# A change to a kernel

A Trainium2 kernel in Tile. Each change is traced through the code before it is run; then its result is given, and at the end why.

## The inputs

From the reference program:

~~~python
D_MODEL = 1024
BATCH = 1
SEQ = 512
DEPTH = 2
CHUNK = 64
N_A_LAYERS = DEPTH // 2
N_B_LAYERS = DEPTH - N_A_LAYERS
A_WIDTH = 2 * D_MODEL
A_GROUP_LEN = 128
A_HEAD_CH = 128
A_HEADS = A_WIDTH // A_HEAD_CH
B_HEAD_DIM = 64
B_HEADS = D_MODEL // B_HEAD_DIM
B_WIDTH = B_HEADS * B_HEAD_DIM
B_PREV_CHUNKS = 8
B_BAND = (B_PREV_CHUNKS + 1) * CHUNK
B_LEFT_PAD = B_PREV_CHUNKS * CHUNK
REL_CLIP = 256
N_REL = 2 * REL_CLIP + 1
EPS = 1e-6
NEG_INF = -1e30
DEPTH_2 = 1
HG_HEADS = 8
HG_DIM = 128
HG_WIDTH = HG_HEADS * HG_DIM
HG_CHUNK = 32
MLA_HEADS = 8
QK_NOPE = 128
QK_ROPE = 64
QK_DIM = QK_NOPE + QK_ROPE
V_DIM = 128
Q_LORA = 3 * D_MODEL // 8
KV_LORA = D_MODEL // 4
MLA_WIDTH = MLA_HEADS * V_DIM
Q_BLOCK = 128
ROPE_THETA = 10000.0
N_BRANCH = 2
IN_SPLITS = (HG_WIDTH, HG_WIDTH, HG_WIDTH, HG_WIDTH,
             Q_LORA, KV_LORA, QK_ROPE, MLA_WIDTH,
             N_BRANCH * D_MODEL)
IN_COLS = sum(IN_SPLITS)
_drawn_inputs = setup_inputs
def setup_inputs(seed=0):
    out = dict(first_inputs(seed))
    for name, value in second_inputs(seed + 1).items():
        if name != "x":
            out[name + "_2"] = value
    return out
def setup_inputs(seed=0):
    import zlib
    import numpy as np
    out = dict(_drawn_inputs(seed))
    spreads = {}
    factors = {'a_norm_g': 3.305,
     'a_ln_g': 8.0,
     'a_ln_b': 8.0,
     'kv_norm_g': 8.0,
     'b_norm_g': 8.0,
     'final_norm_g': 2.71,
     'norm_g_2': 5.962,
     'b_gate_2': 8.0,
     'lb_logits_2': 8.0,
     'hg_norm_g_2': 28.646,
     'q_a_g_2': 8.0,
     'kv_a_g_2': 8.0,
     'final_norm_g_2': 7.745}
    for name, (base, spread) in spreads.items():
        noise = np.random.default_rng([zlib.crc32(name.encode()), seed]).standard_normal(out[name].shape)
        drawn = base * np.exp(spread * noise) if base else spread * noise
        out[name] = __import__('jax').numpy.asarray(drawn.astype(out[name].dtype))
    for name, factor in factors.items():
        out[name] = (out[name] * factor).astype(out[name].dtype)
    return out
~~~

## The kernel

This version passes the check below. Parts that the changes do not touch are left out, as marked.

~~~python
from contextlib import ExitStack
import concourse.bass as bass
import concourse.tile as tile
from concourse import mybir
from concourse._compat import with_exitstack
F32 = mybir.dt.float32
F32R = mybir.dt.float32r
U32 = mybir.dt.uint32
ACTF = mybir.ActivationFunctionType
ALU = mybir.AluOpType
AX = mybir.AxisListType
S = 512
D = 1024
EPS = 1e-6
NEG = -1e30
GAIN_COLS = {"a": 0, "kv": 8, "b": 16, "f": 24, "n2": 32, "f2": 40, "bg": 48, "lb": 64, "hg": 80, "qa": 81, "kva": 84}
N_GAIN = 86
HANK = 639
FILL = [("cq", 0), ("cq", 1), ("cq", 2), ("ckv", 0), ("ckv", 1), ("kr", 0), ("g0", 0), ("g0", 1)]
def chunk_order():
    o = []
    o += [("av", g, j) for g in range(4) for j in range(4)]
    for h in range(9):
        o += [("au", h), ("az", h)]
    o += [("ao", 0, m) for m in range(8)]
    for h in range(9, 16):
        o += [("au", h), ("az", h)]
    o += [("ao", 1, m) for m in range(8)]
    o += [("bv", g, j) for g in range(2) for j in range(4)]
    o += [("bk", m) for m in range(8)]
    o += [("bq", g, j) for g in range(2) for j in range(4)]
    o += [("bz", m) for m in range(8)]
    o += [("bo", m) for m in range(8)]
    o += [("hi", g, j) for g in range(2) for j in range(4)]
    o += [("hz", g, j) for g in range(2) for j in range(4)]
    for h in range(8):
        o += [("hf", h), ("hq", h), FILL[h]]
    o += [("g0", m) for m in range(2, 8)]
    o += [("pa", m) for m in range(4)]
    o += [("vm", 0), ("vm", 1), ("qr", 0), ("qr", 1)]
    o += [("pa", m) for m in range(4, 8)]
    o += [("kn", 0), ("qn", 0), ("mz", 0), ("qn", 1), ("mz", 1), ("mz", 2)]
    o += [("kn", 1), ("qn", 2), ("mz", 3), ("mz", 4), ("qn", 3), ("mz", 5), ("mz", 6), ("mz", 7)]
    o += [("g1", m) for m in range(4)]
    for m in range(4):
        o += [("pb", m), ("g1", m + 4)]
    o += [("pb", m) for m in range(4, 8)]
    o += [("wo", g, j) for g in range(2) for j in range(4)]
    return o
ORDER = chunk_order()
WIDTH = {"qn": 768, "qr": 768}
@with_exitstack
def kernel_body(ctx: ExitStack, tc: tile.TileContext, wall, x_t, gains, ln_gb, ws_t, b_s, hank, c_mats,
                          c_scan, c_hgmask, c_causal, c_cos, c_sin, f2, out):
    nc = tc.nc
    ctx.enter_context(tc.manual_schedule())
    wp = ctx.enter_context(tc.tile_pool(name="wp", bufs=3))
    cp = ctx.enter_context(tc.tile_pool(name="cp", bufs=1))
    up = ctx.enter_context(tc.tile_pool(name="up", bufs=80))
    sp = ctx.enter_context(tc.tile_pool(name="sp", bufs=24))
    dp = ctx.enter_context(tc.tile_pool(name="dp", bufs=4))
    pp = ctx.enter_context(tc.tile_pool(name="pp", bufs=8, space=bass.MemoryType.PSUM))
    dr = ctx.enter_context(tc.tile_pool(name="dr", bufs=1, space=bass.MemoryType.DRAM))
    def U(dt=F32):
        return up.tile([128, S], dt, tag="u", name="u")
    fixed = {}
    def P(k=None):
        if k in fixed:
            return fixed[k]
        return pp.tile([128, S], F32, tag="p", name="p")
    def fix():
        fixed.update({k: P() for k in ("s0", "s1", "st", "t0", "t1", "av", "z0", "z1")})
    def Sm(n=4):
        return sp.tile([128, 16], F32, tag="s", name="s")[:, 0:n]
    def Dt():
        return dp.tile([128, 128], F32, tag="d", name="d")
    def mm(o, l, r, start, stop):
        nc.tensor.matmul(o, l, r, start=start, stop=stop)
    def tsl(t):
        return slice(t * 128, t * 128 + 128)
    act = nc.scalar.activation
    vec = nc.vector
    def tt(o, a, b, op):
        vec.tensor_tensor(o, a, b, op)
    def ts(o, a, s1, op0, s2=None, op1=None):
        if op1 is None:
            vec.tensor_scalar(o, a, s1, None, op0)
        else:
            vec.tensor_scalar(o, a, s1, s2, op0, op1)
    def stt(o, a, s, b, op0, op1):
        vec.scalar_tensor_tensor(o, a, s, b, op0, op1)
    def copy_a(o, a, scale=1.0):
        act(o, a, ACTF.Copy, scale=scale)
    def copy_v(o, a, scale=None):
        if scale is None:
            vec.tensor_copy(o, a)
        else:
            ts(o, a, scale, ALU.mult)
    bg = []
    def pump(n=1):
        for _ in range(n):
            if bg:
                bg.pop(0)()
    def drain():
        while bg:
            bg.pop(0)()
    class Weights:
        def __init__(self):
            self.i = 0
            self.nd = 0
            self.ns = 0
            self.raw = {}
            self.hl = {}
        def load(self):
            i = self.nd
            if i >= len(ORDER):
                return
            n = WIDTH.get(ORDER[i][0], 1024)
            r = wp.tile([128, 1024], F32, tag="raw", name="raw", bufs=3)
            if i == 0:
                nc.sync.dma_start(r[:, 0:512], wall[i, :, 0:512])
                nc.scalar.dma_start(r[:, 512:1024], wall[i, :, 512:1024])
            else:
# ... lines 124 to 126 left out
        def split(self, mid=None):
            i = self.ns
            if i >= len(ORDER):
                return
            while self.nd <= i:
                self.load()
            r, n = self.raw.pop(i)
            h = wp.tile([128, 1024], F32R, tag="wh", name="wh")
            l = wp.tile([128, 1024], F32R, tag="wl", name="wl")
            for a, b in ((0, 512), (512, 1024)) if i == 0 else ((0, n),):
                copy_a(h[:, a:b], r[:, a:b])
                tt(l[:, a:b], r[:, a:b], h[:, a:b], ALU.subtract)
                if mid is not None and a == 0:
                    mid()
            self.hl[i] = (h, l)
            self.ns += 1
        def next(self, key):
            i = self.i
            assert ORDER[i] == key, (i, ORDER[i], key)
            while self.ns <= i + 2 and self.ns < len(ORDER):
                self.split()
            while self.nd <= i + 4 and self.nd < len(ORDER):
                self.load()
            self.i += 1
            pump()
            return self.hl.pop(i)
    W = Weights()
    cm = cp.tile([128, 384], F32, name="cm")
    ident, flip, ones = cm[:, 0:128], cm[:, 128:256], cm[:, 256:384]
    gt = cp.tile([128, N_GAIN], F32, name="gt")
    mhalf = cp.tile([128, 16], F32, name="mhalf")
    def gain(name, m):
        c = GAIN_COLS[name] + m
        return gt[:, c:c + 1]
    nc.sync.dma_start(gt, gains)
    nc.gpsimd.memset(mhalf, -0.5)
    warm = U()
    vec.memset(warm, 0.0)
    copy_a(mhalf[:, 8:9], mhalf[:, 0:1])
    warm_ps = P()
    for _ in range(3):
        mm(warm_ps, warm[:, 0:128], warm, True, True)
    def fm_mm(ps, h, l, xs, w_of, kts, first, last):
        n = len(kts)
        for a, kt in enumerate(kts):
            mm(ps, w_of(h, kt), xs[kt][0], first and a == 0, False)
            mm(ps, w_of(l, kt), xs[kt][0], False, False)
        for a, kt in enumerate(kts):
            mm(ps, w_of(h, kt), xs[kt][1], False, last and a == n - 1)
    def w8(t, kt):
        return t[:, kt * 128:kt * 128 + 128]
    def fm(key, xs):
        h, l = W.next(key)
        ps = P()
        fm_mm(ps, h, l, xs, w8, range(8), True, True)
        return ps
    def fm_late(keys, xs, late=1, mid=None):
        hs = []
        pss = []
        for key in keys:
            h, l = W.next(key)
            ps = P()
            fm_mm(ps, h, l, xs, w8, range(8 - late), True, False)
            if mid is not None:
                mid()
                mid = None
            hs.append((h, l))
            pss.append(ps)
        for (h, l), ps in zip(hs, pss):
            fm_mm(ps, h, l, xs, w8, range(8 - late, 8), False, True)
        return pss
    def tm(name, g, xs, hooks=()):
        pss = [P() for _ in range(4)]
        for j in range(4):
            if j < len(hooks):
                hooks[j]()
            h, l = W.next((name, g, j))
            its = [(i, t) for i in range(2) for t in range(4)]
            if j == 3 and g:
                its = [(i, t) for t in range(4) for i in range(2)]
            for i, t in its:
                kt = 2 * j + i
                wh, wl = h[:, i * 512:i * 512 + 512], l[:, i * 512:i * 512 + 512]
                mm(pss[t], xs[kt][0][:, tsl(t)], wh, kt == 0, False)
                mm(pss[t], xs[kt][0][:, tsl(t)], wl, False, False)
                mm(pss[t], xs[kt][1][:, tsl(t)], wh, False, kt == 7)
        return pss
    class Stats:
        def __init__(self):
            self.acc = None
        def add(self, x, scale=1.0):
            sq = U()
            act(sq, x, ACTF.Square, scale=scale)
            if self.acc is None:
                self.acc = sq
            else:
                nc.gpsimd.tensor_tensor(self.acc, self.acc, sq, ALU.add)
        def add_all(self, xs):
            sq = [U() for _ in xs]
            for o, x in zip(sq, xs):
                act(o, x, ACTF.Square)
            for i in (1, 2, 3):
                nc.gpsimd.tensor_tensor(sq[0], sq[0], sq[i], ALU.add)
            for i in (5, 6, 7, 0):
                tt(sq[4], sq[4], sq[i], ALU.add)
            self.acc = sq[4]
        def cols(self):
            ps = P()
            for t in range(4):
                mm(ps[:, t:t + 1], self.acc[:, tsl(t)], ones[:, 0:1], True, True)
            self.acc = None
            return ps[:, 0:4]
    def rs_col(ms_src, n):
        ms, r = Sm(), Sm()
        ts(ms, ms_src, 1.0 / n, ALU.mult, EPS, ALU.add)
        nc.gpsimd.tensor_tensor(r, ms, mhalf[:, 0:4], ALU.pow)
        return r
    def bcast(rc):
        ps = P()
        for t in range(4):
            dg = Dt()
            ts(dg, ident, rc[:, t:t + 1], ALU.mult)
            mm(ps[:, tsl(t)], ones, dg, True, True)
        o = U()
        copy_a(o, ps)
        return o
    def split_scaled(x, g):
        h, l = U(F32R), U(F32R)
        copy_a(h, x, g)
        stt(l, x, g, h, ALU.mult, ALU.subtract)
        return h, l
    def split_plain(x):
        h, l = U(F32R), U(F32R)
        copy_a(h, x)
        tt(l, x, h, ALU.subtract)
        return h, l
    def normed(x, g, rbc):
        tmp = U()
        stt(tmp, x, g, rbc, ALU.mult, ALU.mult)
        return split_plain(tmp)
    def normed_bg(dst, xs, gs, rbc, per=1):
        tmps = {}
        hs = {}
        def step(i):
            if i < len(xs):
                tmps[i] = U()
                stt(tmps[i], xs[i], gs[i], rbc[0], ALU.mult, ALU.mult)
                hs[i] = U(F32R)
                copy_a(hs[i], tmps[i])
            if i > 0:
                l = U(F32R)
                tt(l, tmps.pop(i - 1), hs[i - 1], ALU.subtract)
                dst.append((hs[i - 1], l))
        n = len(xs) + 1
        for i0 in range(0, n, per):
            bg.append(lambda i0=i0: [step(i) for i in range(i0, min(n, i0 + per))])
    def norm_hooks(stats, box, pre=None):
        def h1():
            box["col"] = (pre or (lambda: rs_col(stats.cols(), D)))()
        def h2():
            box["bc"] = [bcast(box["col"])]
        return h1, h2
    X = []
    XS = []
# ... lines 291 to 298 left out
    def load_mix(i):
        b = U()
        nc.gpsimd.dma_start(b, bass.AP(b_s.tensor, b_s.offset + i * 512, [[0, 128], [1, 512]]))
        bs_t.append(b)
        w = U()
        nc.gpsimd.dma_start(w, ws_t[:, i * 512:i * 512 + 512])
        nc.gpsimd.memset(w.rearrange("p (h t) -> p h t", t=128)[64:128, :, 0:64], 0.0)
        ws_tiles.append(w)
# ... lines 307 to 315 left out
    V = [[None] * 4 for _ in range(4)]
    stats = [cp.tile([128, 24], F32, name=f"bn{t}") for t in range(4)]
    rbox = {}
    XN = []
    def nop():
        pass
    h1, h2 = norm_hooks(st, rbox)
    for g in range(4):
        pss = tm("av", g, XS, ((nop, nop, nop, h1), (nop, h2), (), ())[g])
# ... lines 325 to 343 left out
    def ln_group(g):
        gb, bb = U(), U()
        nc.gpsimd.dma_start(gb, bass.AP(ln_gb.tensor, ln_gb.offset + g * 512, [[0, 128], [1, 512]]))
        nc.gpsimd.dma_start(bb, bass.AP(ln_gb.tensor, ln_gb.offset + 2048 + g * 512, [[0, 128], [1, 512]]))
        def step(t):
            v = V[t][g]
            stt(v, v, mu[t][:, 0:1], gb, ALU.subtract, ALU.mult)
            stt(v, v, lrs[:, t:t + 1], bb, ALU.mult, ALU.add)
        for t in range(4):
            bg.append(lambda t=t: step(t))
    def gm_uz(h):
        ps = fm(("au", h), XN)
        u = U()
        act(u, ps, ACTF.Gelu_apprx_tanh)
        ps = fm(("az", h), XN)
        th, sz = U(), U()
        act(th, ps, ACTF.Tanh, scale=0.5)
        stt(sz, th, 1.0, ps, ALU.add, ALU.mult)
        return u, sz
    def gm_mix(h, u, sz):
        ps = P()
        g, o = h // 4, (h % 4) * 128
        for t in range(4):
            mm(ps[:, tsl(t)], V[t][g][:, o:o + 128], ws_tiles[g][:, o:o + 128], True, True)
        m = U()
        tt(m.rearrange("p (g t) -> p g t", t=128), ps.rearrange("p (g t) -> p g t", t=128),
           bs_t[g][:, o:o + 128].unsqueeze(1).broadcast_to((128, 4, 128)), ALU.add)
        stt(m, m, 0.5, u, ALU.mult, ALU.mult)
        tt(m, m, sz, ALU.mult)
        return split_plain(m)
    ln_group(0)
    pend = None
    Y = []
    X1 = [None] * 8
    for h in range(16):
        if h == 9:
# ... lines 380 to 383 left out
            Y = []
# ... lines 385 to 393 left out
    XK = []
    def a_fin(m, ps):
        tt(X[m], X[m], ps, ALU.add)
        XK.append(split_scaled(X[m], gain("kv", m)))
        stB.add(X[m])
    for m, ps in enumerate(fm_late([("ao", 1, 0), ("ao", 1, 1)], Y)):
        a_fin(m, ps)
    for m in range(2, 8):
        a_fin(m, fm(("ao", 1, m), Y))
    del Y, V
    VB = [[None] * 2 for _ in range(4)]
    XB = []
    for g in range(2):
        pss = tm("bv", g, XK, (nop,) + norm_hooks(stB, rbox) if g == 0 else ())
        if g == 0:
            r1 = rbox["col"]
            r1b = rbox["bc"][0]
            normed_bg(XB, X, [gain("b", kt) for kt in range(8)], [r1b])
        for t in range(4):
            v = U()
            copy_a(v, pss[t], r1[:, t:t + 1])
            VB[t][g] = v
    K = []
    for m in range(8):
        ps = fm(("bk", m), XK)
        k = U()
        tt(k, ps, r1b, ALU.mult)
        K.append(k)
    del XK
    def stack_hl(src, ro, eng):
        o = U(F32R)
        b = 64 - ro
        copy_a(o[ro:ro + 64, 128:512], src[ro:ro + 64, 128:512])
        eng.tensor_tensor(o[b:b + 64, 128:512], src[ro:ro + 64, 128:512], o[ro:ro + 64, 128:512], ALU.subtract)
        return o
    KD, KQ = {}, {}
    def b_dup(h):
        if h < 16:
            src = K[h // 2][64 * (h % 2):64 * (h % 2) + 64, :]
            kd = U()
            nc.sync.dma_start(kd[0:64, :], src)
            nc.sync.dma_start(kd[64:128, :], src)
            KD[h] = kd
    def q_stack(h):
        if h < 16:
            KQ[h] = (stack_hl(Q[h // 2], 64 * (h % 2), nc.gpsimd),) + KQ[h]
    def b_stack(h):
        if h < 16:
            kd = KD[h]
            kh, kl = U(F32R), U(F32R)
            copy_a(kh, kd)
            nc.gpsimd.tensor_tensor(kl, kd, kh, ALU.subtract)
            KQ[h] = kh, kl
    for h in range(3):
        b_dup(h)
    b_stack(0)
    b_stack(1)
    QT = [[None] * 2 for _ in range(4)]
    for g in range(2):
        pss = tm("bq", g, XB)
        for t in range(4):
            q = U()
            (copy_a if t % 2 else copy_v)(q, pss[t], 0.125)
            QT[t][g] = q
    def b_q(m):
        ps = P()
        for t in range(4):
            nc.tensor.transpose(ps[:, tsl(t)], QT[t][m // 4][:, (m % 4) * 128:(m % 4) * 128 + 128], flip)
        q = U()
        (copy_a if m % 2 else copy_v)(q, ps)
        return q
    Q = {}
    def softmax_max(get_in0, get_in1, scale):
        pr = [U(), U(), U()]
        def view(i):
            return (pr[1][:, 384:512], pr[2][:, 0:256], pr[1][:, 0:384], pr[0])[i]
        mx, nm, sm = Sm(), Sm(), Sm()
        for i in (3, 2, 0, 1):
            vec.tensor_tensor_reduce(view(i), get_in0(i), get_in1(i), 1.0, -3e38, ALU.add, ALU.max, mx[:, i:i + 1])
        ts(nm, mx, -scale, ALU.mult)
        return view, nm, sm
    def softmax_exp(view, nm, sm, scale):
        for i in (3, 2, 0, 1):
            act(view(i), view(i), ACTF.Exp, bias=nm[:, i:i + 1], scale=scale, accum_out=sm[:, i:i + 1])
    def softmax_norm(view, nm, sm):
        rs = Sm()
        vec.reciprocal(rs, sm)
        for i in (3, 2, 0, 1):
            ts(view(i), view(i), rs[:, i:i + 1], ALU.mult)
    def score_banks():
        b = [P("s0"), P("s1"), P("st")]
        return lambda i: (b[1][:, 384:512], b[2][:, 256:512], b[1][:, 0:384], b[0])[i]
    def transpose_probs(view, perm):
        b = [P("t0"), P("t1"), P("st")]
        spots = [b[0], b[1][:, 0:384], b[2][:, 0:256], b[1][:, 384:512]]
        for i in (3, 2, 0, 1):
            for kb in range(i + 1):
                nc.tensor.transpose(spots[kb][:, tsl(i - kb)], view(i)[:, tsl(kb)], perm)
        return b
    def evac_probs(b):
        o = [U(), U(), U()]
        copy_a(o[0], b[0])
        vec.tensor_copy(o[1], b[1])
        copy_a(o[2][:, 0:256], b[2][:, 0:256])
        return [o[0], o[1][:, 0:384], o[2][:, 0:256], o[1][:, 384:512]]
    def b_bias(h):
        hb = U()
        nc.sync.dma_start(hb, bass.AP(hank.tensor, hank.offset + h * HANK, [[1, 128], [1, 512]]))
        nc.gpsimd.memset(hb[64:128, 448:512], NEG)
        return hb
    bias_t = {0: b_bias(0), 1: b_bias(1)}
    def b_scores(h):
        m, ro = h // 2, 64 * (h % 2)
        sc = score_banks()
        kd, (qs, kh, kl) = KD.pop(h), KQ.pop(h)
        for i in (3, 2, 0, 1):
            n = 128 * (i + 1)
            if i:
                mm(sc(i), qs[:, tsl(i)], kh[:, 0:n], True, False)
                mm(sc(i), qs[:, tsl(i)], kl[:, 0:n], False, True)
            else:
                mm(sc(i), Q[m][ro:ro + 64, tsl(i)], kd[ro:ro + 64, 0:n], True, True)
        return sc
    def b_soft(h, sc):
        hb = bias_t.pop(h)
        if h + 2 < 16:
            bias_t[h + 2] = b_bias(h + 2)
        return softmax_max(sc, lambda i: hb[:, 384 - 128 * i:512], 1.0)
    def b_av(m, pts):
        ps = P("av")
        for kb in range(4):
            for hh in range(2):
                h = 2 * m + hh
                mm(ps[64 * hh:64 * hh + 64, kb * 128:512], VB[kb][h // 8][:, (h % 8) * 64:(h % 8) * 64 + 64],
                   pts[hh][kb], kb == 0, kb == 3)
        return ps
    def silu2(ps):
        th, sz = U(), U()
        act(th, ps, ACTF.Tanh, scale=0.5)
        stt(sz, th, 1.0, ps, ALU.add, ALU.mult)
        return sz
    def gated(ps, sz):
        y = U()
        stt(y, ps, 0.5, sz, ALU.mult, ALU.mult)
        h, l = U(F32R), U(F32R)
        copy_a(h, y)
        nc.gpsimd.tensor_tensor(l, y, h, ALU.subtract)
        return h, l
    YB = []
    SZ = {}
    PT = {}
    zst = {}
    def z_half(h):
        m = h // 2
        wh, wl, ps = zst[m]
        kts = range(4 * (h % 2), 4 * (h % 2) + 4)
        fm_mm(ps, wh, wl, XB, w8, kts, h % 2 == 0, h % 2 == 1)
    Q[0] = b_q(0)
    q_stack(0)
    q_stack(1)
    for m in range(1, 8):
        Q[m] = b_q(m)
    fix()
    zst[0] = W.next(("bz", 0)) + (P("z0"),)
    z_half(0)
    prev = b_soft(0, b_scores(0))
    softmax_exp(*prev, 1.0)
    softmax_norm(*prev)
    for h in range(16):
        cur = prev
        more, m, mp = h + 1 < 16, h // 2, h // 2 - 1
        av = h % 2 == 0 and h >= 2
        if h:
            z_half(h)
        b_stack(h + 2)
        if more:
            nsc = b_scores(h + 1)
        tb = transpose_probs(cur[0], flip)
        b_dup(h + 3)
        if more:
            prev = b_soft(h + 1, nsc)
        if h % 2:
            SZ[m] = silu2(zst.pop(m)[2])
        if av:
            avp = b_av(mp, (PT.pop(h - 2), PT.pop(h - 1)))
        if h % 2 and more:
            zst[m + 1] = W.next(("bz", m + 1)) + (P(("z0", "z1")[(m + 1) % 2]),)
        q_stack(h + 2)
        PT[h] = evac_probs(tb)
        if more:
            softmax_exp(*prev, 1.0)
        if av:
            YB.append(gated(avp, SZ.pop(mp)))
        if more:
            softmax_norm(*prev)
    fixed.clear()
    gn = Sm(8)
    tt(gn, gt[:, 24:32], gt[:, 32:40], ALU.mult)
    st1, st2 = Stats(), Stats()
    XO = []
    def b_fin(m, ps):
        tt(X[m], X[m], ps, ALU.add)
        XO.append(split_scaled(X[m], gn[:, m:m + 1]))
        st1.add(X[m])
        st2.add(X[m], gain("f", m))
    def last_pair():
        YB.append(gated(b_av(7, (PT.pop(14), PT.pop(15))), SZ.pop(7)))
    for m, ps in enumerate(fm_late([("bo", 0), ("bo", 1)], YB, mid=last_pair)):
        b_fin(m, ps)
    del XB, K, Q, QT, VB
    for m in range(2, 8):
        b_fin(m, fm(("bo", m), YB))
    del YB
    def res_scales():
        r3 = rs_col(st1.cols(), D)
        ms2 = st2.cols()
        a, b = Sm(), Sm()
        tt(a, r3, r3, ALU.mult)
        tt(b, a, ms2, ALU.mult)
        r4 = rs_col(b, D)
        rr = Sm()
        tt(rr, r3, r4, ALU.mult)
        rbox["r3"] = r3
        return rr
    VH = [[None] * 2 for _ in range(4)]
    XN = []
    x3d = dr.tile([128, 4, 1024], F32, name="x3d")
    for g in range(2):
        def h3():
            rbox["r3b"] = [bcast(rbox["r3"])]
        pss = tm("hi", g, XO, (nop,) + norm_hooks(None, rbox, res_scales) + (h3,) if g == 0 else ())
        if g == 0:
            rr = rbox["col"]
            normed_bg(XN, X, [gn[:, kt:kt + 1] for kt in range(8)], rbox["bc"], 3)
        for t in range(4):
            v = U()
            copy_a(v, pss[t], rr[:, t:t + 1])
            VH[t][g] = v
    del XO
    def spill(t):
        o = [U(), U()]
        for g in range(2):
            ps = P()
            for i in range(4):
                nc.tensor.transpose(ps[:, tsl(i)], X3[4 * g + i][:, tsl(t)], ident)
            copy_a(o[g], ps)
            nc.gpsimd.dma_start(x3d[:, t, g * 512:g * 512 + 512], o[g])
        if t == 3:
            X3.clear()
    def make_x3(i):
        for kt in (2 * i, 2 * i + 1):
            x3 = U()
            stt(x3, X[kt], gain("f", kt), rbox["r3b"][0], ALU.mult, ALU.mult)
            X3.append(x3)
    X3 = []
    for i in range(4):
        bg.append(lambda i=i: make_x3(i))
    for t in range(4):
        bg.append(lambda t=t: spill(t))
    lbw = [Sm(8) for _ in range(4)]
    mx8, l0, l1 = Sm(8), gt[:, 64:72], gt[:, 72:80]
    tt(mx8, l0, l1, ALU.max)
    tt(lbw[0], l0, mx8, ALU.subtract)
    tt(lbw[1], l1, mx8, ALU.subtract)
    act(lbw[0], lbw[0], ACTF.Exp)
    act(lbw[1], lbw[1], ACTF.Exp)
    lsum = Sm(8)
    tt(lsum, lbw[0], lbw[1], ALU.add)
    vec.reciprocal(lsum, lsum)
    lb_t = cp.tile([128, 16], F32, name="lb_t")
    lb, lb1 = lb_t[:, 0:8], lb_t[:, 8:16]
    tt(lb, lbw[0], lsum, ALU.mult)
    ts(lb1, lb, -1.0, ALU.mult, 1.0, ALU.add)
    SZ = [[None] * 2 for _ in range(4)]
    for g in range(2):
        pss = tm("hz", g, XN)
        for t in range(4):
            sg = U()
# ... lines 672 to 676 left out
    hg_m = up.tile([128, S], U32, tag="u", name="u")
# ... lines 678 to 682 left out
    def c32(t):
        return t.rearrange("p (n h c) -> p n h c", h=2, c=32)
    def c64(t):
        return t.rearrange("p (n c) -> p n c", c=64)
    class Head:
        pass
    def hg_f(h, ps):
        s = Head()
        s.h = h
        sf = U()
        act(sf, ps, ACTF.Sigmoid)
        s.f = U()
        ts(s.f, sf, lb1[:, h:h + 1], ALU.mult, lb[:, h:h + 1], ALU.add)
        return s
    def hg_q(s, ps):
        sg = U()
        act(sg, ps, ACTF.Sigmoid)
        s.q = U()
        tt(s.q, ps, sg, ALU.mult)
# ... lines 702 to 713 left out
        s.km, s.kp, s.qm, s.qp, s.qq = U(), U(), U(), U(), U()
# ... lines 715 to 718 left out
        def scaled(o, a, n0, n1, c0, c1):
            tt(c64(o)[:, n0:n1:2, :], c64(a)[:, n0:n1:2, :], dn[:, c0:c1:2].unsqueeze(2).broadcast_to((128, (n1 - n0 + 1) // 2, 64)),
               ALU.mult)
# ... lines 722 to 726 left out
    def hg_scores(s):
        ps, pt = P(), P()
# ... lines 729 to 740 left out
        vec.copy_predicated(s.p, hg_m, ps)
    def vh(s, t):
        return VH[t][s.h // 4][:, (s.h % 4) * 128:(s.h % 4) * 128 + 128]
    def hg_state(s):
        ps = P()
        for G in range(3):
            mm(ps[:, tsl(G)], s.kt[:, tsl(G)], vh(s, G), True, True)
        s.w = U()
        vec.tensor_copy(s.w[:, 0:128], ps[:, 0:128])
        for G in (1, 2):
            stt(s.w[:, tsl(G)], s.w[:, tsl(G - 1)], s.dg[:, G - 1:G], ps[:, tsl(G)], ALU.mult, ALU.add)
    def hg_out(s):
        ps = P()
        ss, sq = Sm(), U()
        for G in range(4):
            mm(ps[:, tsl(G)], s.p[:, tsl(G)], vh(s, G), True, G == 0)
            if G:
                mm(ps[:, tsl(G)], s.qq[:, tsl(G)], s.w[:, tsl(G - 1)], False, True)
        for G in range(4):
            act(sq[:, tsl(G)], ps[:, tsl(G)], ACTF.Square, accum_out=ss[:, G:G + 1])
        s.o = ps
        s.r = rs_col(ss, 128)
    def hg_y(s):
        y = U()
        for G in range(4):
            stt(y[:, tsl(G)], s.o[:, tsl(G)], s.r[:, G:G + 1],
                SZ[G][s.h // 4][:, (s.h % 4) * 128:(s.h % 4) * 128 + 128], ALU.mult, ALU.mult)
        s.y = y
    def hg_t(s):
        ps = P()
        for G in range(4):
            nc.tensor.transpose(ps[:, tsl(G)], s.y[:, tsl(G)], ident)
        YA.append(split_scaled(ps, gain("hg", 0)))
    cos_t, sin_t, caus = U(), U(), U()
# ... lines 775 to 777 left out
    def rope(ps):
        a, b, o = U(), U(), U()
        tt(a, ps, cos_t, ALU.mult)
        for j in range(4):
            i = j ^ 1
            tt(b[32 * j:32 * j + 32], ps[32 * i:32 * i + 32], sin_t[32 * j:32 * j + 32], ALU.mult)
        tt(o, a, b, ALU.add)
        return o
    hb_g = Sm(16)
    ts(hb_g, gt[:, 48:64], 0.5, ALU.mult)
    def gate_out(ps, col):
        o = U()
        act(o, ps, ACTF.Tanh, bias=hb_g[:, col:col + 1], scale=0.5)
        return o
    def gate(key, col):
        return gate_out(fm(key, XN), col)
    YA, G0, cq, ckv = [], [], [], []
    stq, stk = Stats(), Stats()
    def fill(h):
        key = FILL[h]
        ps = fm(key, XN)
        if key[0] == "kr":
            rbox["kp"] = rope(ps)
        elif key[0] == "g0":
            G0.append(gate_out(ps, key[1]))
        else:
            c = U()
            copy_a(c, ps)
            (stq if key[0] == "cq" else stk).add(ps)
            (cq if key[0] == "cq" else ckv).append(c)
    prev = prev2 = None
    for h in range(10):
        if h < 8:
            s = hg_f(h, fm(("hf", h), XN))
        else:
            s = None
            G0.append(gate(("g0", 2 * h - 14), 2 * h - 14))
        if prev is not None:
            hg_scores(prev)
        if prev2 is not None:
            hg_y(prev2)
        if h < 8:
            hg_q(s, fm(("hq", h), XN))
        else:
            G0.append(gate(("g0", 2 * h - 13), 2 * h - 13))
        if prev is not None:
            hg_state(prev)
        if prev2 is not None:
            hg_t(prev2)
        if h < 8:
            hg_prep(s)
            fill(h)
        if prev is not None:
            hg_out(prev)
        prev, prev2 = s, prev
    del VH, pm, kma, scan_m, hg_m, SZ
    kp = rbox["kp"]
    rq, rk = rs_col(stq.cols(), 384), rs_col(stk.cols(), 256)
    G0.append(gate(("g0", 6), 6))
    rqb, rkb = bcast(rq), bcast(rk)
    CQ, CK = [], []
    normed_bg(CK, ckv, [gain("kva", m) for m in range(2)], [rkb])
    normed_bg(CQ, cq, [gain("qa", m) for m in range(3)], [rqb])
    G0.append(gate(("g0", 7), 7))
    MA = []
    def proj_a(m):
        ps = fm(("pa", m), YA)
        stt(G0[m], G0[m], 1.0, ps, ALU.add, ALU.mult)
        MA.append(G0[m])
    for m in range(4):
        proj_a(m)
    VM = [[None] * 2 for _ in range(4)]
    for g in range(2):
        h, l = W.next(("vm", g))
        for t in range(4):
            ps = P()
            for kt in range(2):
                wh, wl = h[:, kt * 512:kt * 512 + 512], l[:, kt * 512:kt * 512 + 512]
                mm(ps, CK[kt][0][:, tsl(t)], wh, kt == 0, False)
                mm(ps, CK[kt][0][:, tsl(t)], wl, False, False)
                mm(ps, CK[kt][1][:, tsl(t)], wh, False, kt == 1)
            v = U()
            copy_a(v, ps)
            VM[t][g] = v
    def small_fm(h, l, j, xs):
        n = len(xs)
        ps = P()
        fm_mm(ps, h, l, xs, lambda w, kt: w[:, (j * n + kt) * 128:(j * n + kt) * 128 + 128], range(n), True, True)
        return ps
    QR = []
    for i in range(2):
        h, l = W.next(("qr", i))
        for j in range(2):
            QR.append(rope(small_fm(h, l, j, CQ)))
    for m in range(4, 8):
        proj_a(m)
    del YA
    QN, KN = {}, {}
    def load_kn(i):
        h, l = W.next(("kn", i))
        for j in range(4):
            k = U()
            copy_a(k, small_fm(h, l, j, CK))
            KN[4 * i + j] = k
    def load_qn(i):
        h, l = W.next(("qn", i))
        for j in range(2):
            q = U()
            copy_a(q, small_fm(h, l, j, CQ))
            QN[2 * i + j] = q
    QS = {}
    def m_stack(h):
        if h < 8:
            QS[h] = stack_hl(QR[h // 2], 64 * (h % 2), vec)
    def m_scores(h):
        sc = score_banks()
        ro = 64 * (h % 2)
        qs = QS.pop(h)
        for i in (3, 2, 0, 1):
            n = 128 * (i + 1)
            mm(sc(i), QN[h][:, tsl(i)], KN[h][:, 0:n], True, False)
            if i:
                mm(sc(i), qs[:, tsl(i)], kph[:, 0:n], False, False)
                mm(sc(i), qs[:, tsl(i)], kpl[:, 0:n], False, True)
            else:
                mm(sc(i), QR[h // 2][ro:ro + 64, tsl(i)], kp[ro:ro + 64, 0:n], False, True)
        del QN[h], KN[h]
        m_stack(h + 2)
        return softmax_max(sc, lambda i: caus[:, 384 - 128 * i:512], 192.0 ** -0.5)
    def m_av(h, pt):
        ps = P("av")
        for kb in range(4):
            mm(ps[:, kb * 128:512], VM[kb][h // 4][:, (h % 4) * 128:(h % 4) * 128 + 128], pt[kb], kb == 0, kb == 3)
        return ps
    YM = []
    SZ = {}
    kph, kpl = split_plain(kp)
    m_stack(0)
    m_stack(1)
    load_kn(0)
    load_qn(0)
    prev = m_scores(0)
    softmax_exp(*prev, 192.0 ** -0.5)
    softmax_norm(*prev)
    last = None
    for h in range(8):
        cur = prev
        if h + 1 < 8:
            if h + 1 == 4:
                load_kn(1)
            if (h + 1) % 2 == 0:
                load_qn((h + 1) // 2)
            prev = m_scores(h + 1)
            softmax_exp(*prev, 192.0 ** -0.5)
            softmax_norm(*prev)
        SZ[h] = silu2(fm(("mz", h), XN))
        pt = evac_probs(transpose_probs(cur[0], ident))
        if last is not None:
            YM.append(gated(m_av(h - 1, last), SZ.pop(h - 1)))
        last = pt
    G1 = [gate(("g1", 0), 8)]
    YM.append(gated(m_av(7, last), SZ.pop(7)))
    for m in range(1, 4):
        G1.append(gate(("g1", m), 8 + m))
    MG = []
    for m in range(8):
        ps = fm(("pb", m), YM)
        b = U()
        stt(b, G1[m], 1.0, ps, ALU.add, ALU.mult)
        tt(b, b, MA[m], ALU.add)
        MG.append(split_scaled(b, 0.5))
        if m < 4:
            G1.append(gate(("g1", m + 4), 12 + m))
    del XN, YM, MA, G1
    X4 = [[U(), U()] for _ in range(4)]
    gb = [U(), U()]
    for g in range(2):
        nc.gpsimd.dma_start(gb[g], bass.AP(f2.tensor, f2.offset + g * 512, [[0, 128], [1, 512]]))
        for t in range(4):
            nc.gpsimd.dma_start(X4[t][g], x3d[:, t, g * 512:g * 512 + 512])
    ss, ms, rf = Sm(8), Sm(4), Sm(4)
    def o_sum(g, t, ps):
        x = X4[t][g]
        tt(x, x, ps, ALU.add)
        act(U(), x, ACTF.Square, accum_out=ss[:, 4 * g + t:4 * g + t + 1])
    pss = tm("wo", 0, MG)
    for t in range(4):
        o_sum(0, t, pss[t])
        ts(ms[:, t:t + 1], ss[:, t:t + 1], 1.0 / D, ALU.mult, EPS, ALU.add)
        tt(X4[t][0], X4[t][0], gb[0], ALU.mult)
    pss = tm("wo", 1, MG)
    for t in range(4):
        o_sum(1, t, pss[t])
        m, r = ms[:, t:t + 1], rf[:, t:t + 1]
        stt(m, ss[:, 4 + t:5 + t], 1.0 / D, m, ALU.mult, ALU.add)
        nc.gpsimd.tensor_tensor(r, m, mhalf[:, 0:1], ALU.pow)
        copy_a(X4[t][0], X4[t][0], r)
        stt(X4[t][1], X4[t][1], r, gb[1], ALU.mult, ALU.mult)
        nc.scalar.dma_start(out[t * 128:t * 128 + 128, 0:512], X4[t][0])
        nc.sync.dma_start(out[t * 128:t * 128 + 128, 512:1024], X4[t][1])
def pack(inputs):
    import numpy as np
    f = {k: np.asarray(v) for k, v in inputs.items()}
    aw, ao = f["a_w_in"][0], f["a_w_out"][0]
    wkv, wqz, bo = f["w_kv"], f["b_w_qz"][0], f["b_w_out"][0]
    w2, uq, ukv = f["w_in_2"][0], f["w_uq_2"][0], f["w_ukv_2"][0]
    pa, pb, wo = f["w_proj_a_2"][0], f["w_proj_b_2"][0], f["w_out_2"][0]
    def fmaj(w, c, r=0):
        return w[r:r + 1024, c:c + 128].reshape(8, 128, 128).transpose(1, 0, 2)
    def tmaj(w, c, j):
        return w[j * 256:j * 256 + 256, c:c + 512].reshape(2, 128, 512).transpose(1, 0, 2)
    def low(w):
        return w.reshape(-1, 128, w.shape[1]).transpose(1, 0, 2)
    def chunk(key):
        n, a = key[0], key[1]
        if n == "av":
            return tmaj(aw, 2048 + 512 * a, key[2])
        if n == "bv":
            return tmaj(wkv, 1024 + 512 * a, key[2])
        if n == "bq":
            return tmaj(wqz, 512 * a, key[2])
        if n == "hi":
            return tmaj(w2, 2048 + 512 * a, key[2])
        if n == "hz":
            return tmaj(w2, 3072 + 512 * a, key[2])
        if n == "wo":
            return tmaj(wo, 512 * a, key[2])
        if n == "ao":
            return fmaj(ao, 128 * key[2], 1024 * a)
        if n == "kr":
            kr = w2[:, 4736:4800]
            return fmaj(np.concatenate([kr, kr], axis=1), 0)
        if n == "vm":
            return low(np.concatenate([ukv[:, h * 256 + 128:h * 256 + 256] for h in range(4 * a, 4 * a + 4)], axis=1))
        if n == "kn":
            return np.stack([low(ukv[:, h * 256:h * 256 + 128]) for h in range(4 * a, 4 * a + 4)], axis=1)
        if n == "qn":
            return np.stack([low(uq[:, h * 192:h * 192 + 128]) for h in (2 * a, 2 * a + 1)], axis=1)
        if n == "qr":
            return np.stack([low(np.concatenate([uq[:, h * 192 + 128:h * 192 + 192] for h in (2 * q, 2 * q + 1)], axis=1))
                             for q in (2 * a, 2 * a + 1)], axis=1)
        src, base = {"au": (aw, 0), "az": (aw, 4096), "bk": (wkv, 0), "bz": (wqz, 1024), "bo": (bo, 0),
                     "hf": (w2, 1024), "hq": (w2, 0), "cq": (w2, 4096), "ckv": (w2, 4480),
                     "mz": (w2, 4800), "g0": (w2, 5824), "g1": (w2, 6848), "pa": (pa, 0), "pb": (pb, 0)}[n]
        return fmaj(src, base + 128 * a)
    wall = np.zeros((len(ORDER), 128, 1024), np.float32)
    for i, key in enumerate(ORDER):
        c = chunk(key).reshape(128, -1)
        wall[i, :, :c.shape[1]] = c
    def cols(v):
        return np.asarray(v).reshape(-1, 128).T
# ... lines 1029 to 1053 left out
def kernel(**inputs):
# ... lines 1055 to 1061 left out
    args = [nc.dram_tensor(k, a.shape, _mybir.dt.from_np(a.dtype), kind="ExternalInput").ap() for k, a in arrays.items()]
    out = nc.dram_tensor("out_0_dram", (512, 1024), _mybir.dt.float32, kind="ExternalOutput").ap()
# ... lines 1064 to 1068 left out
~~~

## The check

Each version is built for the chip and then run in the instruction-level simulator with its race detector on. The run must end, and the outputs must be finite and agree with the reference within bounds. A version can fail by a data race, a semaphore race, a deadlock, NaN or inf, wrong values, a read of memory that it has not written, or a refusal by the build. The simulator fills memory that was never written with NaN and refuses most reads of bytes that still belong to an earlier tile. Tile gives a tile its slot at its first write; tiles of one tag take their slots in the order in which the code first writes them, while other ready work may be reordered; a deadlock over slots is found when the kernel is built. The race detector takes semaphore waits and drains, with what follows from them, as order. Queue order serves between TensorE's matmuls and transposes, except in the row-tile case below; on another engine it does not order a compute instruction's write after an earlier compute instruction's read, whatever the distance. It also counts as data races, when nothing orders them, two engines on one PSUM bank and 32-partition quadrant, reads included; two matmuls from different row tiles of one tiling mode into one bank and quadrant; and two Pool instructions in which different Q7 cores both read or both write the same 16 partitions, the cores being counted from each operand's start partition. A wait on an engine's compute instruction covers its earlier compute instructions. Most reads of SBUF or PSUM bytes last written under another tensor's name are refused, padding included.

## Change 1, to the kernel above

~~~diff
--- before.py
+++ after.py
@@ -37,10 +37,9 @@
         o += [("hf", h), ("hq", h), FILL[h]]
     o += [("g0", m) for m in range(2, 8)]
     o += [("pa", m) for m in range(4)]
-    o += [("vm", 0), ("vm", 1), ("qr", 0), ("qr", 1)]
-    o += [("pa", m) for m in range(4, 8)]
-    o += [("kn", 0), ("qn", 0), ("mz", 0), ("qn", 1), ("mz", 1), ("mz", 2)]
-    o += [("kn", 1), ("qn", 2), ("mz", 3), ("mz", 4), ("qn", 3), ("mz", 5), ("mz", 6), ("mz", 7)]
+    o += [("vm", 0), ("vm", 1), ("qr", 0), ("pa", 4), ("kn", 0), ("qn", 0)]
+    o += [("pa", 5), ("pa", 6), ("qr", 1), ("pa", 7)]
+    o += [("mz", 0), ("qn", 1), ("mz", 1), ("kn", 1), ("mz", 2), ("qn", 2), ("mz", 3), ("mz", 4), ("qn", 3), ("mz", 5), ("mz", 6), ("mz", 7)]
     o += [("g1", m) for m in range(4)]
     for m in range(4):
         o += [("pb", m), ("g1", m + 4)]
@@ -58,7 +57,7 @@
     cp = ctx.enter_context(tc.tile_pool(name="cp", bufs=1))
     up = ctx.enter_context(tc.tile_pool(name="up", bufs=80))
     sp = ctx.enter_context(tc.tile_pool(name="sp", bufs=24))
-    dp = ctx.enter_context(tc.tile_pool(name="dp", bufs=4))
+    dp = ctx.enter_context(tc.tile_pool(name="dp", bufs=8))
     pp = ctx.enter_context(tc.tile_pool(name="pp", bufs=8, space=bass.MemoryType.PSUM))
     dr = ctx.enter_context(tc.tile_pool(name="dr", bufs=1, space=bass.MemoryType.DRAM))
     def U(dt=F32):
@@ -68,6 +67,10 @@
         if k in fixed:
             return fixed[k]
         return pp.tile([128, S], F32, tag="p", name="p")
+    rot = []
+    def P3():
+        rot.append(0)
+        return P(("z0", "z1", "av")[len(rot) % 3])
     def fix():
         fixed.update({k: P() for k in ("s0", "s1", "st", "t0", "t1", "av", "z0", "z1")})
     def Sm(n=4):
@@ -175,9 +178,9 @@
             mm(ps, w_of(h, kt), xs[kt][1], False, last and a == n - 1)
     def w8(t, kt):
         return t[:, kt * 128:kt * 128 + 128]
-    def fm(key, xs):
+    def fm(key, xs, bank=None):
         h, l = W.next(key)
-        ps = P()
+        ps = (bank or P)()
         fm_mm(ps, h, l, xs, w8, range(8), True, True)
         return ps
     def fm_late(keys, xs, late=1, mid=None):
@@ -448,13 +451,6 @@
         b_dup(h)
     b_stack(0)
     b_stack(1)
-    QT = [[None] * 2 for _ in range(4)]
-    for g in range(2):
-        pss = tm("bq", g, XB)
-        for t in range(4):
-            q = U()
-            (copy_a if t % 2 else copy_v)(q, pss[t], 0.125)
-            QT[t][g] = q
     def b_q(m):
         ps = P()
         for t in range(4):
@@ -548,17 +544,30 @@
         wh, wl, ps = zst[m]
         kts = range(4 * (h % 2), 4 * (h % 2) + 4)
         fm_mm(ps, wh, wl, XB, w8, kts, h % 2 == 0, h % 2 == 1)
-    Q[0] = b_q(0)
-    q_stack(0)
-    q_stack(1)
-    for m in range(1, 8):
+    QT = [[None] * 2 for _ in range(4)]
+    def q_first():
+        for m in range(4):
+            Q[m] = b_q(m)
+            if m == 0:
+                q_stack(0)
+                q_stack(1)
+    def soft_first():
+        v = b_soft(0, b_scores(0))
+        softmax_exp(*v, 1.0)
+        softmax_norm(*v)
+        rbox["b"] = v
+    for g in range(2):
+        pss = tm("bq", g, XB, (nop, q_first, soft_first) if g else ())
+        for t in range(4):
+            q = U()
+            (copy_a if t % 2 else copy_v)(q, pss[t], 0.125)
+            QT[t][g] = q
+    zst[0] = W.next(("bz", 0)) + (P(),)
+    z_half(0)
+    for m in range(4, 8):
         Q[m] = b_q(m)
+    prev = rbox.pop("b")
     fix()
-    zst[0] = W.next(("bz", 0)) + (P("z0"),)
-    z_half(0)
-    prev = b_soft(0, b_scores(0))
-    softmax_exp(*prev, 1.0)
-    softmax_norm(*prev)
     for h in range(16):
         cur = prev
         more, m, mp = h + 1 < 16, h // 2, h // 2 - 1
@@ -618,6 +627,7 @@
     VH = [[None] * 2 for _ in range(4)]
     XN = []
     x3d = dr.tile([128, 4, 1024], F32, name="x3d")
+    mad = dr.tile([128, 8, S], F32, name="mad")
     for g in range(2):
         def h3():
             rbox["r3b"] = [bcast(rbox["r3"])]
@@ -839,13 +849,19 @@
     normed_bg(CK, ckv, [gain("kva", m) for m in range(2)], [rkb])
     normed_bg(CQ, cq, [gain("qa", m) for m in range(3)], [rqb])
     G0.append(gate(("g0", 7), 7))
-    MA = []
+    MA = {}
     def proj_a(m):
         ps = fm(("pa", m), YA)
         stt(G0[m], G0[m], 1.0, ps, ALU.add, ALU.mult)
-        MA.append(G0[m])
+        nc.sync.dma_start(mad[:, m, :], G0[m])
+        G0[m] = None
     for m in range(4):
         proj_a(m)
+    def split_ps(ps):
+        h, l = U(F32R), U(F32R)
+        copy_a(h, ps)
+        tt(l, ps, h, ALU.subtract)
+        return h, l
     VM = [[None] * 2 for _ in range(4)]
     for g in range(2):
         h, l = W.next(("vm", g))
@@ -856,95 +872,145 @@
                 mm(ps, CK[kt][0][:, tsl(t)], wh, kt == 0, False)
                 mm(ps, CK[kt][0][:, tsl(t)], wl, False, False)
                 mm(ps, CK[kt][1][:, tsl(t)], wh, False, kt == 1)
-            v = U()
-            copy_a(v, ps)
-            VM[t][g] = v
+            if t < 3:
+                VM[t][g] = split_ps(ps)
+            else:
+                VM[t][g] = U()
+                copy_a(VM[t][g], ps)
     def small_fm(h, l, j, xs):
         n = len(xs)
-        ps = P()
+        ps = P3()
         fm_mm(ps, h, l, xs, lambda w, kt: w[:, (j * n + kt) * 128:(j * n + kt) * 128 + 128], range(n), True, True)
         return ps
     QR = []
-    for i in range(2):
+    def load_qr(i):
         h, l = W.next(("qr", i))
         for j in range(2):
             QR.append(rope(small_fm(h, l, j, CQ)))
-    for m in range(4, 8):
-        proj_a(m)
-    del YA
     QN, KN = {}, {}
     def load_kn(i):
         h, l = W.next(("kn", i))
         for j in range(4):
-            k = U()
-            copy_a(k, small_fm(h, l, j, CK))
-            KN[4 * i + j] = k
+            KN[4 * i + j] = split_ps(small_fm(h, l, j, CK))
     def load_qn(i):
         h, l = W.next(("qn", i))
         for j in range(2):
-            q = U()
-            copy_a(q, small_fm(h, l, j, CQ))
-            QN[2 * i + j] = q
+            QN[2 * i + j] = split_ps(small_fm(h, l, j, CQ))
     QS = {}
     def m_stack(h):
         if h < 8:
-            QS[h] = stack_hl(QR[h // 2], 64 * (h % 2), vec)
+            QS[h] = stack_hl(QR[h // 2], 64 * (h % 2), nc.gpsimd)
+    D0 = {}
+    def m_first(h):
+        if h < 8:
+            D0[h] = Dt(), Dt()
+            for o, (a, b) in zip(D0[h], (QN[h], KN[h])):
+                nc.gpsimd.tensor_tensor(o, a[:, 0:128], b[:, 0:128], ALU.add)
     def m_scores(h):
         sc = score_banks()
         ro = 64 * (h % 2)
-        qs = QS.pop(h)
+        qs, (qh, ql), (kh, kl), (q0, k0) = QS.pop(h), QN.pop(h), KN.pop(h), D0.pop(h)
         for i in (3, 2, 0, 1):
             n = 128 * (i + 1)
-            mm(sc(i), QN[h][:, tsl(i)], KN[h][:, 0:n], True, False)
             if i:
+                mm(sc(i), qh[:, tsl(i)], kh[:, 0:n], True, False)
+                mm(sc(i), qh[:, tsl(i)], kl[:, 0:n], False, False)
+                mm(sc(i), ql[:, tsl(i)], kh[:, 0:n], False, False)
                 mm(sc(i), qs[:, tsl(i)], kph[:, 0:n], False, False)
                 mm(sc(i), qs[:, tsl(i)], kpl[:, 0:n], False, True)
             else:
+                mm(sc(i), q0, k0, True, False)
                 mm(sc(i), QR[h // 2][ro:ro + 64, tsl(i)], kp[ro:ro + 64, 0:n], False, True)
-        del QN[h], KN[h]
-        m_stack(h + 2)
-        return softmax_max(sc, lambda i: caus[:, 384 - 128 * i:512], 192.0 ** -0.5)
+        return sc
+    def m_soft(sc):
+        return softmax_max(sc, lambda i: caus[:, 384 - 128 * i:512], MSC)
+    def m_evac(b):
+        hl, p3 = [], Dt()
+        src = (b[0], b[1][:, 0:384], b[2][:, 0:256])
+        for ps in src:
+            n = ps.shape[1]
+            hl.append((U(F32R)[:, 0:n], U(F32R)[:, 0:n]))
+        for (h, l), ps in zip(hl, src):
+            copy_a(h, ps)
+            tt(l, ps, h, ALU.subtract)
+        copy_a(p3, b[1][:, 384:512])
+        return hl, p3
     def m_av(h, pt):
-        ps = P("av")
-        for kb in range(4):
-            mm(ps[:, kb * 128:512], VM[kb][h // 4][:, (h % 4) * 128:(h % 4) * 128 + 128], pt[kb], kb == 0, kb == 3)
+        hl, p3 = pt
+        ps = P3()
+        c = slice((h % 4) * 128, (h % 4) * 128 + 128)
+        for kb in range(3):
+            (vh, vl), (ph, pl), o = VM[kb][h // 4], hl[kb], ps[:, kb * 128:512]
+            mm(o, vh[:, c], ph, kb == 0, False)
+            mm(o, vl[:, c], ph, False, False)
+            mm(o, vh[:, c], pl, False, False)
+        mm(ps[:, 384:512], VM[3][h // 4][:, c], p3, False, True)
         return ps
+    MSC = 192.0 ** -0.5
+    kph, kpl = split_plain(kp)
+    load_qr(0)
+    m_stack(0)
+    m_stack(1)
+    proj_a(4)
+    load_kn(0)
+    load_qn(0)
+    m_first(0)
+    m_first(1)
+    proj_a(5)
+    prev = m_soft(m_scores(0))
+    softmax_exp(*prev, MSC)
+    proj_a(6)
+    softmax_norm(*prev)
+    load_qr(1)
+    m_stack(2)
+    proj_a(7)
+    del YA
     YM = []
     SZ = {}
-    kph, kpl = split_plain(kp)
-    m_stack(0)
-    m_stack(1)
-    load_kn(0)
-    load_qn(0)
-    prev = m_scores(0)
-    softmax_exp(*prev, 192.0 ** -0.5)
-    softmax_norm(*prev)
-    last = None
+    fix()
     for h in range(8):
         cur = prev
-        if h + 1 < 8:
-            if h + 1 == 4:
-                load_kn(1)
-            if (h + 1) % 2 == 0:
-                load_qn((h + 1) // 2)
-            prev = m_scores(h + 1)
-            softmax_exp(*prev, 192.0 ** -0.5)
+        more = h < 7
+        zps = fm(("mz", h), XN, P3)
+        if more:
+            nsc = m_scores(h + 1)
+        tb = transpose_probs(cur[0], ident)
+        if more:
+            prev = m_soft(nsc)
+        SZ[h] = silu2(zps)
+        if h:
+            avp = m_av(h - 1, pt)
+        if more:
+            softmax_exp(*prev, MSC)
+        if h:
+            YM.append(gated(avp, SZ.pop(h - 1)))
+        if h in (0, 2, 4):
+            load_qn(h // 2 + 1)
+        if h == 1:
+            load_kn(1)
+        pt = m_evac(tb)
+        m_stack(h + 3)
+        if more:
             softmax_norm(*prev)
-        SZ[h] = silu2(fm(("mz", h), XN))
-        pt = evac_probs(transpose_probs(cur[0], ident))
-        if last is not None:
-            YM.append(gated(m_av(h - 1, last), SZ.pop(h - 1)))
-        last = pt
+        m_first(h + 2)
+    fixed.clear()
     G1 = [gate(("g1", 0), 8)]
-    YM.append(gated(m_av(7, last), SZ.pop(7)))
+    YM.append(gated(m_av(7, pt), SZ.pop(7)))
     for m in range(1, 4):
         G1.append(gate(("g1", m), 8 + m))
+    def load_ma(m):
+        MA[m] = U()
+        nc.sync.dma_start(MA[m], mad[:, m, :])
+    load_ma(0)
+    load_ma(1)
     MG = []
     for m in range(8):
         ps = fm(("pb", m), YM)
         b = U()
         stt(b, G1[m], 1.0, ps, ALU.add, ALU.mult)
-        tt(b, b, MA[m], ALU.add)
+        tt(b, b, MA.pop(m), ALU.add)
+        if m < 6:
+            load_ma(m + 2)
         MG.append(split_scaled(b, 0.5))
         if m < 4:
             G1.append(gate(("g1", m + 4), 12 + m))
@@ -965,16 +1031,21 @@
         o_sum(0, t, pss[t])
         ts(ms[:, t:t + 1], ss[:, t:t + 1], 1.0 / D, ALU.mult, EPS, ALU.add)
         tt(X4[t][0], X4[t][0], gb[0], ALU.mult)
-    pss = tm("wo", 1, MG)
-    for t in range(4):
-        o_sum(1, t, pss[t])
-        m, r = ms[:, t:t + 1], rf[:, t:t + 1]
-        stt(m, ss[:, 4 + t:5 + t], 1.0 / D, m, ALU.mult, ALU.add)
-        nc.gpsimd.tensor_tensor(r, m, mhalf[:, 0:1], ALU.pow)
+    def o_store(t):
+        r = rf[:, t:t + 1]
         copy_a(X4[t][0], X4[t][0], r)
         stt(X4[t][1], X4[t][1], r, gb[1], ALU.mult, ALU.mult)
         nc.scalar.dma_start(out[t * 128:t * 128 + 128, 0:512], X4[t][0])
         nc.sync.dma_start(out[t * 128:t * 128 + 128, 512:1024], X4[t][1])
+    pss = tm("wo", 1, MG)
+    for t in range(4):
+        o_sum(1, t, pss[t])
+        if t:
+            o_store(t - 1)
+        m = ms[:, t:t + 1]
+        stt(m, ss[:, 4 + t:5 + t], 1.0 / D, m, ALU.mult, ALU.add)
+        nc.gpsimd.tensor_tensor(rf[:, t:t + 1], m, mhalf[:, 0:1], ALU.pow)
+    o_store(3)
 def pack(inputs):
     import numpy as np
     f = {k: np.asarray(v) for k, v in inputs.items()}
~~~

### Trace

1. The diff, hunk by hunk.
 - ORDER: reorders qr, pa, kn, qn and mz chunks.
 - `dp` goes from `bufs=4` to 8 (tag d, [128,128] F32).
 - `P3` rotates the fixed banks z0/z1/av, and `fm` gains `bank`.
 - The `bq` loop moves down, with hooks `q_first` and `soft_first`. `zst[0]` uses a plain `P()`, and `fix()` comes later.
 - `mad` is a DRAM tile. `proj_a` stores G0[m] there, and `load_ma` reads it back.
 - `VM` (for t < 3), `KN` and `QN` become F32R pairs (tag u). `D0` and `p3` are on tag d.
 - The MLA prologue and loop are rebuilt, with a second `fix()`/`fixed.clear()`.
 - The tail moves each store one trip later through `o_store`.

2. Chunk order. The calls run `load_qr(0)`, `proj_a(4)`, `load_kn(0)`, `load_qn(0)`, `proj_a(5)`, `proj_a(6)`, `load_qr(1)`, `proj_a(7)`. The loop then runs mz0 qn1, mz1 kn1, mz2 qn2, mz3, mz4 qn3, mz5 to mz7. ORDER lists the same sequence, so the assert in `next` holds.

3. SBUF total in bytes. u is 80*2048 = 163840; raw, wh and wl are 9*4096 = 36864; d is 8*512 = 4096; s is 24*64 = 1536. The printed `cp` tiles are 1536+344+64+384+64 = 2392. The sum is 208728 against about 212992 usable (208 KiB, by the Trainium skill's "SBUF — State Buffer"). Some `cp` tiles may sit in the left-out lines. The printed part leaves 4264, so no refusal can be shown.

4. Does `soft_first` find its PSUM banks while `pss` is open? The four `pss` tiles stay live through the tm. `q_first` uses four more, each freed by its copy in `b_q`. `score_banks` then takes three of those. Slots come from what is free, since long-lived X tiles share a tag with hundreds of short ones. Live banks: 4+3 = 7 of 8. QT[t][0] is complete from g=0, and `b_q(0..3)` reads only that half. KD[0] and KQ[0] exist, and bias_t is built above. Nothing is missing.

5. Banks after the first `fix()`. The plain zst[0] bank joins s0, s1, st, t0 and t1, making 6. silu2 at h=1 ends it before z1 is first written at h=2. av makes 7 and z0 at h=4 makes 8. That fits.

6. P3 reuse. At h=1, zps is read by silu2, then avp is written in the next bank and read by `gated`. `load_kn(1)` makes four more rotations, all after those reads in code, and the dependencies between same-bank accesses are tracked. At the second `fix()` the prologue banks have had their last reads. No open accumulation group is overwritten.

7. Accumulation flags in `m_scores`. For i=2 in s1[:,0:384] the group ends before i=0 starts in s1[:,384:512]. `mm(sc(i), q0, k0, True, False)` then starts there, and the start clears bits, not finished data. In `m_av`, kb=0 starts all 512 columns and later kb add to a suffix. Sound.

8. Index supply. `m_first(h+2)`: at h=0 QN[2] comes from `load_qn(1)`; at h=2 QN[4] comes from `load_qn(2)` and KN[4] from `load_kn(1)` at h=1; at h=4 QN[6] comes from `load_qn(3)`. `m_stack(h+3)` at h=1 reads QR[2] from `load_qr(1)`. `m_first` on GpSimd has only SBUF operands, which is legal. Tag d holds at most the four D0 tiles plus a few, within 8.

9. Does tag u, with 80 slots, hold the new prologue? MLA operands now cost two tiles each, and YA still lives for `proj_a(5..7)`. Just after `proj_a(4)`, tiles with a later read are:
 - XN: 8 pairs, 16 (mz reads).
 - cos_t, sin_t, caus: 3 (`load_qr(1)`, softmax).
 - YA: 8 pairs, 16.
 - G0[5], G0[6], G0[7]: 3.
 - VM: three t times two g times 2, plus 2, is 14.
 - CQ: 3 pairs, 6. CK: 2 pairs, 4, read by `load_kn(1)`.
 - kp, kph, kpl: 3. QR[0], QR[1]: 2. QS[0], QS[1]: 2.
 The sum is 16+3+16+3+14+6+4+3+2+2 = 69.

10. `load_kn(0)` adds four pairs: 77. `load_qn(0)`, j=0, adds a pair: 79. For j=1, `copy_a(h, ps)` takes slot 80, and `tt(l, ps, h, ALU.subtract)` needs an 81st. Could one of the 80 be released earlier? The CK and CQ pairs have reads inside the loop. G0[4] has already left. rqb, rkb, cq and ckv are finished: seven pumps (g0 7, pa 0 to 3, vm 0, vm 1) complete both `normed_bg` lists. The first release after this in code is G0[5], via `stt(G0[m], ...)` in `proj_a(5)` and its DMA. That stt is a Vector instruction behind the blocked `tt`.

11. Can reordering rescue it? The stt needs no new u slot, so a free scheduler might lift it over. The body enters `tc.manual_schedule()`, which suggests code order is kept. In that order, if the only release of a slot stands behind the blocked `tt` on Vector, Vector waits for it: a cycle.

12. A second place gives a cross-check. After `m_scores(0)`, `m_soft` and `proj_a(6)`: XN 16, tables 3, YA 16, G0 1, VM 14, CQ 6, CK 4, kp group 3, QR 2, QS 1, KN 6, QN 2, pr 3, giving 77. In `load_qr(1)` the first rope leaves one o: 78. The second needs a, b and o together: 81 again, before `proj_a(7)` releases G0[7].

13. The other places. `mad` is written in `proj_a` and read in `load_ma` under the same DRAM tile, for m 0 to 7, with tracked dependencies. `o_store(t-1)` follows rf's write for that t, and `o_store(3)` closes the loop. By the Trainium skill's "DMA: Bandwidth & Descriptors" a dependent DMA needs the first one's completion semaphore, which Tile generates here. Values match, apart from dropped low*low terms.

14. Weighing. Indices, banks, flags and DRAM traffic all close. The u tag comes to 81 live tiles against 80, in two places, and the first is met in `load_qn(0)`. A cycle over slots is found at build time. The remaining doubt is whether the scheduler may lift `proj_a(5)`'s stt over the blocked subtract. The forecast is a slot deadlock.

Verdict before the run: it deadlocks (chance of passing: 27 in 100).

### Result

The version passed the check.

## Why change 1 passed

A near version deadlocked:

~~~text
DeadlockException: Deadlock detected!
Tile u_8270 (needed by I-8272, InstActivation from kernel.py::96) is waiting for a slot of tag 'u' (without tag= or offset=, a tile's tag is its name) of pool 'up' (bufs=80); all of that tag's slots are held by u_5510, u_5514, u_5516, u_5520, u_5522, u_5556, u_5558, u_5562, u_5564, u_5568, u_5570, u_5604, u_5606, u_5610, u_5612, u_5614, u_6058, u_6059, u_6060, u_6493, u_6494, u_6690, u_6691, u_6886, u_6887, u_7083, u_7084, u_7151, u_7284, u_7285, u_7350, u_7478, u_7479, u_7544, u_7595, u_7653, u_7668, u_7669, u_7721, u_7759, u_7766, u_7767, u_7819, u_7859, u_7886, u_7896, u_7898, u_7932, u_796 [cut]
[cut]
~~~

From that version to this one:

~~~diff
--- before.py
+++ after.py
@@ -628,4 +628,5 @@
     XN = []
     x3d = dr.tile([128, 4, 1024], F32, name="x3d")
+    mad = dr.tile([128, 8, S], F32, name="mad")
     for g in range(2):
         def h3():
@@ -849,9 +850,10 @@
     normed_bg(CQ, cq, [gain("qa", m) for m in range(3)], [rqb])
     G0.append(gate(("g0", 7), 7))
-    MA = []
+    MA = {}
     def proj_a(m):
         ps = fm(("pa", m), YA)
         stt(G0[m], G0[m], 1.0, ps, ALU.add, ALU.mult)
-        MA.append(G0[m])
+        nc.sync.dma_start(mad[:, m, :], G0[m])
+        G0[m] = None
     for m in range(4):
         proj_a(m)
@@ -997,4 +999,9 @@
     for m in range(1, 4):
         G1.append(gate(("g1", m), 8 + m))
+    def load_ma(m):
+        MA[m] = U()
+        nc.sync.dma_start(MA[m], mad[:, m, :])
+    load_ma(0)
+    load_ma(1)
     MG = []
     for m in range(8):
@@ -1002,5 +1009,7 @@
         b = U()
         stt(b, G1[m], 1.0, ps, ALU.add, ALU.mult)
-        tt(b, b, MA[m], ALU.add)
+        tt(b, b, MA.pop(m), ALU.add)
+        if m < 6:
+            load_ma(m + 2)
         MG.append(split_scaled(b, 0.5))
         if m < 4:
~~~

The tightest place is tag `u`, 80 slots. After `proj_a(4)`, 69 tiles have later reads; `load_kn(0)` makes 77 and `load_qn(0)` would make 81. What keeps it feasible is `nc.sync.dma_start(mad[:, m, :], G0[m])` with `G0[m] = None`. Each gate tile's last reader is now its own store, so G0[0] to G0[4] are already gone. The blocked `tt` holds Vector, not TensorE, which can go on through the matmuls of `proj_a(5)` to `m_scores(0)`, whose operands need nothing from that `tt`. `m_scores(0)` is the last reader of the QN[0] pair, the KN[0] pair and QS[0], so five tiles go while the last QN low half waits. Under `manual_schedule()` each engine keeps code order and only the order across engines is free; the schedule itself is not printed.

The near version has `MA.append(G0[m])`, read only at `tt(b, b, MA[m], ALU.add)`. It therefore holds 74 at the same point. Three KN pairs fill 80, and the fourth pair's `copy_a` needs an 81st. The message fits: u_8270 is needed by I-8272, an InstActivation, with every slot held. That it is this copy is likely; the list is cut. There `proj_a(5)` would release nothing, and `proj_a(6)` onward takes PSUM tiles after the score banks, which need the missing operands. `load_ma` brings the values back after YA, VM, KN and QN are finished with.

On a chip. No chip run of this version is shown, and a pass in the simulator leaves that open.

The trace in hindsight. Step 11 went wrong. Its counts stand: 69, 77, then 81 in code order. It was right that `manual_schedule()` "suggests code order is kept", so that the `stt` of `proj_a(5)` must stay behind the blocked `tt` on Vector, but it looked for no release on another engine. The check says that first writes within a tag keep code order, while other ready work may be reordered; under `manual_schedule()` that leaves work on another engine.

The printed code shows such work on TensorE to be ready: the matmuls of `proj_a(5)`, then `m_scores(0)`. `while self.ns <= i + 2` has split the weights of pa 5 and pa 6 by the time `next` returns qn 0. YA exists, the product needs one `p` bank and the scores three, and QN[0], KN[0], QS[0] and D0[0] need nothing from the blocked `tt`.

Step 12 repeats the error. Its 77 and 81 recount correctly, but `proj_a(7)` needs no `u` slot either; its weights are already split by `next` of pa 6. Its matmuls on TensorE can release the YA tiles while the last rope output waits. Step 10 stopped at the first release in code order, G0[5], and step 14 doubted only whether that `stt` could be lifted.

To carry over. When live tiles exceed a tag's slots in code order, check whether the releasing instruction itself needs a new slot of that tag, or of another tag queued behind the blocked work. If it needs neither, its inputs are ready and no fixed order on its engine, as under `manual_schedule()`, puts it behind blocked work, Tile may schedule it first.
